# A change to a kernel

A Trainium2 kernel in Tile. Each change is traced through the code before it is run; then its result is given, and at the end why.

## The inputs

From the reference program:

~~~python
D_MODEL = 1024
BATCH = 1
SEQ = 1024
DEPTH = 2
CHUNK = 64
Q_BLOCK = 128
MLA_HEADS = 8
MLA_NOPE = 64
MLA_ROPE = 32
MLA_V = 64
Q_LORA = 384
KV_LORA = 256
ROPE_THETA = 10000.0
SB_HEADS = 8
SB_DIM = 64
C_HEADS = 16
C_DIM = 64
LEFT_CHUNKS = 8
BAND = (LEFT_CHUNKS + 1) * CHUNK
REL_CLIP = 256
D_FF = -(-8 * D_MODEL // (3 * 256)) * 256
EVEN_IN = Q_LORA + KV_LORA + MLA_ROPE + 3 * SB_HEADS * SB_DIM
MIX_EVEN = MLA_HEADS * MLA_V + SB_HEADS * SB_DIM
MIX_ODD = C_HEADS * C_DIM
N_EVEN = (DEPTH + 1) // 2
N_ODD = DEPTH // 2
RMS_EPS = 1e-6
kernel_name = "hybrid_mla_stickbreak_chunkband_encoder"
_drawn_inputs = setup_inputs
def setup_inputs(seed: int = 0) -> dict:
    key = jax.random.key(seed)
    ks = jax.random.split(key, 17)
    f32 = jnp.float32
    def nrm(k, shape, fan_in):
        return jax.random.normal(k, shape, f32) * (fan_in ** -0.5)
    def gain(k, shape):
        return 1.0 + 0.05 * jax.random.normal(k, shape, f32)
    return {
        "x": jax.random.normal(ks[0], (BATCH, SEQ, D_MODEL), f32),
        "ev_w_in": nrm(ks[1], (N_EVEN, D_MODEL, EVEN_IN), D_MODEL),
        "ev_g_cq": gain(ks[2], (N_EVEN, Q_LORA)),
        "ev_w_uq": nrm(ks[3], (N_EVEN, Q_LORA, MLA_HEADS * (MLA_NOPE + MLA_ROPE)), Q_LORA),
        "ev_g_ckv": gain(ks[4], (N_EVEN, KV_LORA)),
        "ev_w_ukv": nrm(ks[5], (N_EVEN, KV_LORA, MLA_HEADS * (MLA_NOPE + MLA_V)), KV_LORA),
        "ev_w_out": nrm(ks[6], (N_EVEN, MIX_EVEN, D_MODEL), MIX_EVEN),
        "od_w_qkv": nrm(ks[7], (N_ODD, D_MODEL, 3 * MIX_ODD), D_MODEL),
        "od_rel_bias": 0.1 * jax.random.normal(ks[8], (N_ODD, C_HEADS, 2 * REL_CLIP + 1), f32),
        "od_w_out": nrm(ks[9], (N_ODD, MIX_ODD, D_MODEL), MIX_ODD),
        "g_mix": gain(ks[10], (DEPTH, D_MODEL)),
        "g_ffn": gain(ks[11], (DEPTH, D_MODEL)),
        "w_gate": nrm(ks[12], (DEPTH, D_MODEL, D_FF), D_MODEL),
        "w_up": nrm(ks[13], (DEPTH, D_MODEL, D_FF), D_MODEL),
        "w_down": nrm(ks[14], (DEPTH, D_FF, D_MODEL), D_FF),
        "g_final": gain(ks[15], (D_MODEL,)),
    }
def setup_inputs(seed=0):
    import zlib
    import numpy as np
    out = dict(_drawn_inputs(seed))
    spreads = {}
    factors = {'ev_g_cq': 8.0, 'ev_g_ckv': 8.0, 'od_rel_bias': 31.517, 'g_ffn': 5.368}
    for name, (base, spread) in spreads.items():
        noise = np.random.default_rng([zlib.crc32(name.encode()), seed]).standard_normal(out[name].shape)
        drawn = base * np.exp(spread * noise) if base else spread * noise
        out[name] = __import__('jax').numpy.asarray(drawn.astype(out[name].dtype))
    for name, factor in factors.items():
        out[name] = (out[name] * factor).astype(out[name].dtype)
    return out
~~~

## The kernel

This version passes the check below. Parts that the changes do not touch are left out, as marked.

~~~python
# ... lines 1 to 3 stand in the diff
import concourse.tile as tile
from concourse import mybir
from concourse._compat import with_exitstack
F32 = mybir.dt.float32
F32R = mybir.dt.float32r
AF = mybir.ActivationFunctionType
ALU = mybir.AluOpType
AX = mybir.AxisListType
P = 128
S = 1024
D = 1024
KD = D // P
HALF = 512
FT = 22
GROUPS = [3, 3, 3, 2]
NEG = -(2.0 ** 100)
ZMAX = 88.0
MM_US = 0.216
HEAP = 60
LOADS = 4
AHEAD = 2
LAG = 2
# ... lines 26 to 32 stand in the diff
        self.u = [([], []), ([], [])]
        self.acc = [None, None]
        self.r = [None, None]
        self.rc = [None, None]
        self.ops = {x: [] for x in ("11", "21", "22", "t1", "t2", "t3", "t4")}
class Weight:
    def __init__(self, parts, per=HALF):
        self.parts, self.per = parts, per
    def at(self, c, n):
# ... lines 42 to 101 stand in the diff
        self.n = 0
        pool = lambda name, bufs, **k: ctx.enter_context(tc.tile_pool(name=name, bufs=bufs, **k))
        self.cp = pool("consts", 1)
        self.wp = pool("weights", 1)
        self.hp = pool("heap", HEAP)
        self.lp = pool("loads", LOADS)
        self.sp = pool("small", 4)
        self.ps = pool("psum", 1, space=bass.MemoryType.PSUM)
        self.dp = pool("spill", 1, space=bass.MemoryType.DRAM)
        self.pending = []
    def nm(self, s):
        self.n += 1
        return f"{s}{self.n}"
    @contextmanager
    def phase(self, name, temps):
        with self.tc.tile_pool(name=name, bufs=1) as self.tp:
            self.temps = temps
            yield
    def unit(self, dt=F32, shape=(P, HALF)):
        return self.hp.tile(list(shape), dt, tag="u", name=self.nm("u"))
    def load(self, src):
        t = self.lp.tile([P, HALF], F32, tag="ld", name=self.nm("ld"))
        self.nc.sync.dma_start(t, src)
        return t
    def tmp(self, role, dt=F32, shape=None):
        bufs, cols = self.temps[role]
        if shape is None:
            shape = (P, 2, HALF) if cols == 1024 else (P, cols)
        return self.tp.tile(list(shape), dt, tag=role, bufs=bufs, name=self.nm(role))
    def bank(self):
        return self.ps.tile([P, HALF], F32, tag="mm", bufs=2, name=self.nm("mm"))
    def banks(self):
        return self.ps.tile([P, 2, HALF], F32, tag="z", bufs=2, name=self.nm("z"))
    def out_bank(self):
        return self.ps.tile([P, HALF], F32, tag="o", bufs=2, name=self.nm("o"))
    def load_consts(self):
# ... lines 138 to 147 left out
        raw = self.tmp("f")
        nc.gpsimd.affine_select(out=raw[:, 0:P], in_=self.ones, pattern=[[-1, P]], compare_op=ALU.is_ge,
                                fill=0.0, base=0, channel_multiplier=1)
        nc.vector.memset(raw[:, P:2 * P], 1.0)
        nc.vector.memset(raw[:, 2 * P:], 0.0)
        self.masks = cp.tile([P, HALF], F32R, name="masks")
        nc.vector.tensor_copy(self.masks, raw)
        self.tri, self.carry_ones = self.masks[:, 0:P], self.masks[:, P:2 * P]
        self.zeros = self.masks[:, 2 * P:3 * P]
        self.negblk = cp.tile([4, 4], F32, name="negblk")
# ... lines 158 to 163 stand in the diff
        if eng[0] == "a":
            self.nc.scalar.copy(hi, src)
        else:
            self.eng(eng).tensor_copy(hi, src)
    def rest(self, eng, lo, src, hi):
        self.eng(eng).tensor_tensor(lo, src, hi.bitcast(F32), ALU.subtract)
    def split(self, src, hi, lo, eng_hi="act", eng_lo="pool"):
        self.round_to(eng_hi, hi, src)
        self.rest(eng_lo, lo, src, hi)
    def wtile(self, t, part, dt):
        if t:
            return self.tmp("v" + part, dt)
        return self.wp.tile([P, HALF], dt, tag="w" + part, bufs=4, name=self.nm("w" + part))
    def weight(self, src, n=1024, eng_hi="act", eng_lo="pool", into=None):
        parts = []
        for c in range(0, n, HALF):
            w = min(HALF, n - c)
            raw = self.wtile(0, "r", F32)
            hi, lo = into[c // HALF] if into else (self.wtile(0, "h", F32R), self.wtile(0, "l", F32R))
            self.nc.sync.dma_start(raw[:, :w], src[:, c:c + w])
            self.split(raw[:, :w], hi[:, :w], lo[:, :w], eng_hi, eng_lo)
            parts.append((hi, lo))
        return Weight(parts)
    def mm3(self, out, wh, wl, xh, xl, first, last, onto=False):
        mm = self.nc.tensor.matmul
        mm(out, wh, xh, start=first, stop=False, skip_group_check=onto)
        mm(out, wh, xl, start=False, stop=False, skip_group_check=onto)
        mm(out, wl, xh, start=False, stop=last, skip_group_check=onto)
    def dense(self, out, w, x, ks, m=P):
        for i, k in enumerate(ks):
            self.mm3(out, *w.at(k * m, m), x[0][k], x[1][k], i == 0, i == len(ks) - 1)
            yield 3 * MM_US
    def now(self, gen):
        for _ in gen:
            pass
    def square_sum(self, acc, t, eng="dve"):
        n = t.shape[-1]
        if acc is None:
            acc = self.unit()[:, :n]
# ... lines 203 to 210 left out
    def rstd(self, acc, dim, ps=None):
        nc = self.nc
        n = acc.shape[-1]
        ps = (self.out_bank() if ps is None else ps)[:, :n]
        nc.tensor.matmul(ps, self.ones, acc, start=True, stop=True)
        v, l, r = (self.unit()[:, :n] for _ in range(3))
        nc.scalar.activation(l, ps, AF.Ln, bias=self.eps, scale=1.0 / dim)
        nc.vector.tensor_scalar(v, ps, -0.5 / dim, -0.5e-6, ALU.mult, ALU.add)
        nc.scalar.activation(r, l, AF.Exp, scale=-0.5)
        nc.vector.tensor_tensor(v, v, r, ALU.mult)
        nc.vector.tensor_tensor(v, v, r, ALU.mult)
        nc.vector.scalar_tensor_tensor(r, v, 1.5, r, ALU.add, ALU.mult)
        return r
    def feed(self, s, hf, t, gi, eng="dve"):
        g = self.g[:, gi:gi + 1]
        hi, lo = self.unit(F32R), self.unit(F32R)
        self.nc.scalar.activation(hi, t, AF.Identity, scale=g)
# ... lines 228 to 230 left out
        s.acc[hf] = self.square_sum(s.acc[hf], t, eng)
    def close(self, s, hf, dim=D, columns=False):
        ps = self.out_bank()
# ... lines 234 to 245 left out
    def start(self, vts, proj):
# ... lines 247 to 252 left out
        def token_values(hf, k):
# ... lines 254 to 262 left out
            wh, wl = vw[k // 4].at(k % 4 * 256, 256)
            for r in range(4):
                ts = slice(r * P, (r + 1) * P)
                self.mm3(psv[hf][:, r // 2, r % 2 * 256:r % 2 * 256 + 256], s.u[hf][0][k][:, ts],
                         s.u[hf][1][k][:, ts], wh, wl, k == 0 and r % 2 == 0, k == KD - 1 and r % 2 == 1)
        def query_key(hf, k):
            if k == 0:
                psq[hf] = [self.bank(), self.bank()]
            for i in range(2):
                self.mm3(psq[hf][i], *qk[i].at(k * P, P), s.u[hf][0][k], s.u[hf][1][k], k == 0, k == KD - 1)
        def root(hf):
            pss[hf] = self.out_bank()
            s.r[hf] = self.rstd(s.acc[hf], D, pss[hf])
        def put(hf):
            for i in range(2):
                self.sb_put(i, psq[hf][i], s.r[hf], proj)
            self.columns(s, hf, pss[hf])
            for b in range(2):
                self.put_values(s, psv[hf][:, b, :], 4 * hf + 2 * b, 256, vts)
        events = [(8 * hf + k, token_values, hf, k) for hf in range(2) for k in range(KD)]
        events += [(8 * hf + k + (2.1, 4.1)[hf], query_key, hf, k) for hf in range(2) for k in range(KD)]
        events += [(7.9, root, 0), (10.2, put, 0), (15.2, root, 1), (99, put, 1)]
        for _, f, *args in sorted(events, key=lambda e: e[0]):
            f(*args)
        return s
    def spill(self, name):
        return [[self.dp.tile([P, HALF], F32, name=f"{name}{h}_{k}") for k in range(KD)] for h in range(2)]
    def out_loads(self, o_row, last, parts):
        for k in range(KD):
            if k != last:
                t, hi, lo = self.load(o_row[k]), self.unit(F32R), self.unit(F32R)
# ... lines 294 to 460 stand in the diff
            for m in range(KD):
                while hold and len(held) < min(m + 3, KD):
# ... lines 463 to 468 stand in the diff
            st.pop(0)()
            if st:
                keep.append(st)
        stages[0]()
        if len(stages) > 1:
            keep.append(list(stages[1:]))
        self.pending = keep
    def flush(self):
        while self.pending:
            keep = []
            for st in self.pending:
                st.pop(0)()
                if st:
                    keep.append(st)
            self.pending = keep
    def weave(self, attn, total, fill, cost):
        done = spent = 0.0
        for w in attn:
            done += w
            while spent < cost * done / total:
                got = next(fill, None)
                if got is None:
                    break
                spent += got
        for _ in fill:
            pass
    def values(self, wsrc, s, kper, nk, ng, vts, hfs):
# ... lines 496 to 500 left out
        for b0 in range(4 * hfs[0], 4 * hfs[-1] + 4, per):
            ps = self.bank()
            for b in range(per):
                hf, r = divmod(b0 + b, 4)
                ts = slice(r * P, (r + 1) * P)
                for k in range(nk):
                    wh, wl = ws[k // kper].at(k % kper * ncol, ncol)
# ... lines 508 to 530 left out
    def sb_put(self, i, ps, r, out):
# ... lines 532 to 537 left out
        up, down = slice(0, 64), slice(64, 128)
# ... lines 539 to 554 left out
        for hf in range(2):
# ... lines 556 to 559 left out
    def sb_step(self, p, hf, j, proj, vt, st, o_d):
# ... lines 561 to 564 left out
        ks = slice(r * P, (r + 1) * P)
        diag = kh == hf
        top = j == 4 * hf + 3
        c0 = r * P if diag else 0
        cs = slice(c0, HALF)
# ... lines 570 to 634 left out
        for hf in range(2):
# ... lines 636 to 642 left out
        self.cs, self.kc = [], []
        w = self.weight(a["w_c"][5], eng_lo="dve")
        for hf in range(2):
# ... lines 646 to 667 left out
        for hf in hfs:
# ... lines 669 to 682 left out
        for hf in hfs:
# ... lines 684 to 691 left out
    def mla_project(self, p, cq, ckv, out, role="c", hfs=(0, 1)):
# ... lines 693 to 708 left out
        qs, ks = proj
# ... lines 710 to 766 left out
        qs, ks = proj
# ... lines 768 to 814 left out
    def band_max(self, hf, proj, tq):
        nc = self.nc
        qs, ks = proj
        m2 = self.sp.tile([P, 2, 4, 2], F32, tag="m2", name=self.nm("m2"))
        for r in range(4):
            i = 4 * hf + r
            for kh in range(hf + 1):
                b0 = max(i - 4, 4 * kh)
                b1 = min(i, 4 * kh + 3)
                n = (b1 - b0 + 1) * P
                k0 = (b0 - 4 * kh) * P
# ... lines 826 to 837 left out
    def band_attend(self, p, hf, proj, tk, vt, o_d):
        nc = self.nc
        mm = nc.tensor.matmul
        qs, ks = proj
        st = {}
        order = [0, 1, 2, 3] if hf == 0 else [3, 4, 5, 6, 7, 2, 1, 0]
        for n, j in enumerate(order):
            kh, r = divmod(j, 4)
            bs = slice(r * P, (r + 1) * P)
            i0, i1 = max(j, 4 * hf), min(j + 4, 4 * hf + 3)
            cs = slice((i0 - 4 * hf) * P, (i1 - 4 * hf + 1) * P)
            xs = slice((i0 - j) * P, (i1 - j + 1) * P)
            def scores(ex, kh=kh, bs=bs, cs=cs, xs=xs):
# ... lines 851 to 854 left out
                nc.vector.tensor_tensor(ex[:, :, cs], z[:, :, cs], tk[:, :, xs], ALU.add)
                nc.scalar.activation(ex[:, :, cs], ex[:, :, cs], AF.Exp)
            self.soft_step(LAG, scores, cs, st, vt, j, n == 0, n == len(order) - 1, (o_d[hf], p, p == 7))
            yield 1.0 - 0.25 * (3 - i1 + i0)
    def with_max(self, steps, maxes, skip, every=1):
        for n, w in enumerate(steps):
            if n >= skip and (n - skip) % every == 0:
                next(maxes, None)
            yield w
        for _ in maxes:
            pass
    def chain(self, *gens):
        for g in gens:
            yield from g
    def free(self, gen):
        for _ in gen:
            yield 0.0
    def ending(self, gen):
        yield from gen
        self.flush()
    def mixer0(self, h_d):
        nc, a = self.nc, self.a
# ... lines 877 to 883 stand in the diff
            proj = ([[], []], [[], []], [])
            u = self.start(vts[0:2], proj)
            vgen = lambda w, g, hf: self.values(w, u, 4, KD, 1, vts[2 * g:2 * g + 2], hf)
            raw = [[[], []], [[], []]]
            cq, ckv = Stream(), Stream()
            va = [[] for _ in range(4)]
            mla = ([[], []], [[], []])
            def prepare():
                yield from self.mla_latent([0, 1, 2], u, raw)
                yield from self.with_max(self.mla_latent([3, 4], u, raw), self.mla_norm(0, raw, cq), 0, 4)
                for hf in range(2):
                    nc.vector.tensor_tensor(self.cs[hf], self.cs[hf], cq.r[hf], ALU.mult)
                queries = self.chain(*[self.mla_query(e, cq, mla[0][e], "f", (0, 1)) for e in range(2)])
                yield from self.with_max(queries, self.mla_norm(1, raw, ckv), 2, 2)
                yield from self.values([a["w_uv"][0]], ckv, 2, 2, 2, va, [0, 1])
                yield from self.mla_keys(0, ckv, mla[1], "f", (0, 1))
                yield from self.free(self.mla_max(0, mla))
            for p in range(4):
                nxt = ([[], []], [[], []], [])
# ... lines 903 to 911 left out
                proj = nxt
            for p in range(4):
                nxt = ([[], []], [[], []])
                first, second = (self.mla_attend(p, hf, mla, va[p], o_d) for hf in range(2))
                top = lambda hf: self.mla_max(hf, mla)
                if p < 3:
                    att = self.chain(self.with_max(first, top(1), 0), self.with_max(second, self.mla_max(0, nxt), 4))
                    fill, cost = self.mla_project(p + 1, cq, ckv, nxt), 13.0
                    if p == 2:
                        fill, cost = self.mla_project(3, cq, ckv, nxt, "c", [0]), 8.0
                    self.weave(att, 7.0, fill, cost)
                else:
                    o_p = [[None] * KD, [None] * KD]
                    first = self.with_max(first, self.out_loads(o_d[0], 3, o_p[0]), 0)
                    second = self.with_max(second, self.out_loads(o_d[1], 3, o_p[1]), 0)
                    fill = self.chain(self.mla_project(3, cq, ckv, mla, "c", [1]), self.free(top(1)))
                    self.weave(self.ending(first), 2.5, fill, 4.0)
                    o_p[0][3] = o_d[0][3]
# ... lines 930 to 943 stand in the diff
                                             vts[2 * g:2 * g + 2], hf)
            self.now(vgen(0, [0, 1]))
            new = lambda: ([[], []], [[], []])
            proj = new()
            self.now(self.band_project(0, u, proj))
            tq, tk = self.band_bias(0, "bias_q"), self.band_bias(0, "bias_k")
            self.now(self.band_max(0, proj, tq))
            for p in range(8):
                nxt, fill, cost, tqn, tkn = new(), iter(()), 0.0, None, None
                if p < 6:
                    fill = self.chain(self.band_project(p + 1, u, nxt), vgen(p // 2 + 1, [p % 2]))
                    cost = 28.0
                elif p == 6:
                    fill, cost = self.band_project(7, u, nxt, [0]), 16.0
                def late(p=p, nxt=nxt):
                    nonlocal tqn, tkn
                    tqn, tkn = self.band_bias(p + 1, "bias_q"), self.band_bias(p + 1, "bias_k")
                    yield from self.band_max(0, nxt, tqn)
                first, second = (self.band_attend(p, hf, proj, tk, vts[p], o_d) for hf in range(2))
                top = self.band_max(1, proj, tq)
                if p < 7:
                    self.weave(self.chain(self.with_max(first, top, 1), self.with_max(second, late(), 4)), 6.8,
                               fill, cost)
                else:
                    o_p = [[None] * KD, [None] * KD]
                    first = self.with_max(first, self.out_loads(o_d[0], 7, o_p[0]), 0)
                    second = self.with_max(second, self.out_loads(o_d[1], 7, o_p[1]), 0)
                    fill = self.chain(self.band_project(7, u, proj, [1]), self.free(top))
                    self.weave(self.ending(first), 2.5, fill, 8.0)
                    o_p[0][7] = o_d[0][7]
# ... lines 974 to 986 stand in the diff
            self.feed(nxt, hf, h, G_MIX1 + m)
            nc.sync.dma_start(h1_d[hf][m], h)
# ... lines 989 to 996 stand in the diff
            hf, cs = parts[n]
            r = self.rstd(acc[n], D)
            per = HALF // (cs.stop - cs.start)
            for k0 in range(0, KD, per):
                y = self.unit()
                for k in range(k0, k0 + per):
                    h = s.h[hf][k][:, cs]
                    eng = nc.vector if n == 2 and k % 3 != 1 else nc.gpsimd
                    eng.tensor_tensor(y[:, (k - k0) * (HALF // per):][:, :HALF // per], h, r, ALU.mult)
                nc.sync.dma_start(a["y"][hf, k0:k0 + per, :, cs].rearrange("k p c -> p k c"),
                                  y.rearrange("p (k c) -> p k c", k=per))
        def to_out(n, m):
            hf, cs = parts[n]
            h = s.h[hf][m][:, cs]
            acc[n] = self.square_sum(acc[n], h)
            nc.scalar.activation(h, h, AF.Identity, scale=self.g[:, G_FIN + m:G_FIN + m + 1])
            if n and m == 0:
                finish(n - 1)
# ... lines 1015 to 1021 stand in the diff
def _ktiles(w, cols):
    w = w[:, cols]
    kt = w.shape[0] // P
    return np.ascontiguousarray(w.reshape(kt, P, w.shape[1]).transpose(1, 0, 2)).reshape(P, -1)
def _mtiles(w, m=P):
    return np.stack([_ktiles(w, np.arange(i, i + m)) for i in range(0, w.shape[1], m)])
def _layout(i):
    out = {}
    xT = np.ascontiguousarray(i["x"][0].T)
    out["x"] = np.ascontiguousarray(xT.reshape(KD, P, 2, HALF).transpose(2, 0, 1, 3))
# ... lines 1032 to 1037 left out
    c.append(np.concatenate([rope, swap, rope, swap]))
# ... lines 1039 to 1057 left out
    out["w_out0"] = _mtiles(i["ev_w_out"][0])
# ... lines 1059 to 1065 left out
    out["w_out1"] = _mtiles(i["od_w_out"][0])
    out["w_gate"] = np.stack([_mtiles(i["w_gate"][l]) for l in range(2)])
    out["w_up"] = np.stack([_mtiles(i["w_up"][l]) for l in range(2)])
    w = np.stack([_mtiles(i["w_down"][l]) for l in range(2)])
    order, i0 = [], 0
# ... lines 1071 to 1110 left out
~~~

## The check

Each version is built for the chip and then run in the instruction-level simulator with its race detector on. The run must end, and the outputs must be finite and agree with the reference within bounds. A version can fail by a data race, a semaphore race, a deadlock, NaN or inf, wrong values, a read of memory that it has not written, or a refusal by the build. The simulator fills memory that was never written with NaN and refuses most reads of bytes that still belong to an earlier tile. Tile gives a tile its slot at its first write; tiles of one tag take their slots in the order in which the code first writes them, while other ready work may be reordered; a deadlock over slots is found when the kernel is built.

## Change 1, to the kernel above

~~~diff
--- before.py
+++ after.py
@@ -1,3 +1,4 @@
+from collections import defaultdict
 from contextlib import ExitStack, contextmanager
 import numpy as np
 import concourse.bass as bass
@@ -26,7 +27,8 @@
 G_MIX0, G_FFN0, G_MIX1, G_FFN1, G_FIN, G_CQ, G_CKV, G_N = 0, 8, 16, 24, 32, 40, 43, 45
 MIX0_TEMPS = {"a": (4, 1024), "b": (3, 1024), "c": (4, 1024), "f": (3, 512)}
 BAND_TEMPS = {"a": (3, 1024), "b": (2, 1024), "f": (2, 512), "bias": (3, 1280), "t": (2, 512), "y": (4, 512)}
-FFN_TEMPS = {"vr": (4, 512), "vh": (4, 512), "vl": (4, 512), "s": (4, 512), "e": (9, 512)}
+FFN_TEMPS = {"vr": (4, 512), "vh": (3, 512), "vl": (3, 512), "s": (4, 512), "e": (8, 512), "x": (3, 512)}
+HI, LO = 4, 3
 class Stream:
     def __init__(self):
         self.h = [[], []]
@@ -42,60 +44,70 @@
         hi, lo = self.parts[c // self.per]
         cs = slice(c % self.per, c % self.per + n)
         return hi[:, cs], lo[:, cs]
+class Pinned:
+    def __init__(self, tc, eng):
+        self.tc, self.eng = tc, eng
+    def __getattr__(self, name):
+        f = getattr(self.eng, name)
+        return lambda *a, **k: self.tc.keep_in_program_order(f(*a, **k))
+class PinnedCore:
+    def __init__(self, tc):
+        nc = tc.nc
+        self.sync = nc.sync
+        self.tensor, self.vector, self.scalar, self.gpsimd = (
+            Pinned(tc, e) for e in (nc.tensor, nc.vector, nc.scalar, nc.gpsimd))
 class Pair:
     def __init__(self, trunk, t, n, srcs):
         self.k, self.t, self.n = trunk, t, n
-        self.srcs, self.raw = srcs, {}
-    def load(self, *names):
-        for x in names:
-            self.raw[x] = self.k.wtile(self.t, "r", F32)
-            self.k.nc.sync.dma_start(self.raw[x][:, :self.n], self.srcs[x])
-    def sums(self):
-        self.load("21", "22")
-        tt, n, r = self.k.nc.vector.tensor_tensor, self.n, self.raw
-        cut = lambda x: x[:, :n]
-        r["s1"], r["s2"] = self.k.tmp("s"), self.k.tmp("s")
-        tt(cut(r["s1"]), cut(r["21"]), cut(r["22"]), ALU.add)
-        tt(cut(r["s2"]), cut(r["s1"]), cut(r["11"]), ALU.subtract)
-        tt(cut(r["21"]), cut(r["11"]), cut(r["21"]), ALU.subtract)
-        tt(cut(r["12"]), cut(r["12"]), cut(r["s2"]), ALU.subtract)
-        r["s3"], r["s4"] = r["21"], r["12"]
-    def operand(self, name):
-        if name in ("11", "12"):
-            self.load(name)
-        k, n = self.k, self.n
-        hi, lo = k.wtile(self.t, "h", F32R), k.wtile(self.t, "l", F32R)
-        k.split(self.raw[name][:, :n], hi[:, :n], lo[:, :n])
-        if name == "12":
-            self.sums()
-        return Weight([(hi, lo)])
+        self.srcs, self.raw, self.parts = srcs, {}, {}
+    def load(self, x, role=None):
+        self.raw[x] = self.k.tmp(role) if role else self.k.wtile(self.t, "r", F32)
+        self.k.nc.sync.dma_start(self.raw[x][:, :self.n], self.srcs[x])
+    def sum(self, x):
+        r = self.raw
+        if x in ("s1", "s2"):
+            r[x] = self.k.tmp("s")
+        else:
+            r[x] = r[{"s3": "21", "s4": "12"}[x]]
+        a, b, op = {"s1": ("21", "22", ALU.add), "s2": ("s1", "11", ALU.subtract), "s3": ("11", "21", ALU.subtract),
+                    "s4": ("12", "s2", ALU.subtract)}[x]
+        n = self.n
+        self.k.nc.vector.tensor_tensor(r[x][:, :n], r[a][:, :n], r[b][:, :n], op)
+    def hi(self, x):
+        t = self.k.wtile(self.t, "h", F32R)
+        self.parts[x] = [t, None]
+        self.k.nc.scalar.copy(t[:, :self.n], self.raw[x][:, :self.n])
+    def lo(self, x):
+        t = self.k.wtile(self.t, "l", F32R)
+        self.parts[x][1] = t
+        n = self.n
+        self.k.rest("dve", t[:, :n], self.raw[x][:, :n], self.parts[x][0][:, :n])
 class Seven:
-    USES = {"1": ("11", "11"), "2": ("12", "21"), "6": ("s2", "t2"), "5": ("s1", "t1"), "7": ("s3", "t3"),
-            "4": ("22", "t4"), "3": ("s4", "22")}
-    def __init__(self, trunk, make, moving, put):
-        self.k, self.make, self.moving, self.put = trunk, make, moving, put
-        self.pairs = None
-        self.y, self.z = [None, None], [None, None]
-    def step(self, p, t):
+    ORDER = "1256374"
+    USES = {"1": ("11", "11"), "2": ("12", "21"), "5": ("s1", "t1"), "6": ("s2", "t2"), "3": ("s4", "22"),
+            "7": ("s3", "t3"), "4": ("22", "t4")}
+    def __init__(self, trunk, pairs, moving, put):
+        self.k, self.pairs, self.moving, self.put = trunk, pairs, moving, put
+        self.when = {}
+        self.x, self.y, self.z = None, [None, None], [None, None]
+    def hi(self, p, t):
+        self.pairs[t].hi(self.USES[p][0])
+    def lo(self, p, t):
+        self.pairs[t].lo(self.USES[p][0])
+    def product(self, p, t):
         k = self.k
-        if self.pairs is None:
-            self.pairs = [self.make(i) for i in range(2)]
+        if self.x is None:
             self.x = k.banks()
-        a, b = self.USES[p]
-        w, xs = self.pairs[t].operand(a), self.moving(b)
         if p == "2":
             self.y[t] = k.out_bank()
         if p == "5":
             self.z[t] = k.bank()
-        ps = self.y[t] if p == "2" else self.z[t] if p in "53" else self.x[:, t, :]
+        a, b = self.USES[p]
+        w, xs = Weight([tuple(self.pairs[t].parts[a])]), self.moving[b]
+        self.ps = self.y[t] if p == "2" else self.z[t] if p in "53" else self.x[:, t, :]
         for i, (xh, xl) in enumerate(xs):
             wh, wl = w.at(i * P, P)
-            k.mm3(ps, wh, wl, xh, xl, p in "125" and i == 0, i == len(xs) - 1, p in "6743")
-        self.put(p, t, ps)
-    def run(self, products):
-        for p in products:
-            for t in range(2):
-                self.step(p, t)
+            k.mm3(self.ps, wh, wl, xh, xl, p in "125" and i == 0, i == len(xs) - 1, p in "6743")
 class Trunk:
     def __init__(self, ctx, tc, a):
         self.tc, self.nc, self.a = tc, tc.nc, a
@@ -158,6 +170,11 @@
         nc.vector.memset(self.negblk, -1.0)
         nc.gpsimd.affine_select(out=self.negblk, in_=self.negblk, pattern=[[1, 4]],
                                 compare_op=ALU.is_equal, fill=0.0, base=0, channel_multiplier=-1)
+    @contextmanager
+    def pinned(self):
+        nc, self.nc = self.nc, PinnedCore(self.tc)
+        yield
+        self.nc = nc
     def eng(self, e):
         return self.nc.gpsimd if e[0] == "p" else self.nc.vector
     def round_to(self, eng, hi, src):
@@ -294,167 +311,242 @@
                 self.split(t, hi, lo, "act", "pool" if k % 2 else "dve")
                 parts[k] = hi, lo
                 yield
-    def out_half(self, hf, w, parts, resid, goff, ks, s, h_d):
-        nc = self.nc
+    def out_half(self, hf, w, parts, resid, ks, s, h_d, early=0):
         o = [x[0] for x in parts], [x[1] for x in parts]
-        ahead = []
+        ahead, wts = [], []
         for m in range(KD):
             while len(ahead) < min(AHEAD, KD - m):
                 ahead.append(self.load(resid(hf, m + len(ahead))))
             x, h = ahead.pop(0), self.unit()
-            wt = self.weight(w[m])
+            while len(wts) < min(early + 1, KD - m):
+                wts.append(self.weight(w[m + len(wts)], eng_lo="dve" if early else "pool"))
             ps = self.bank()
-            yield from self.dense(ps, wt, o, ks)
-            nc.vector.tensor_tensor(h, ps, x, ALU.add)
-            nc.sync.dma_start(h_d[hf][m], h)
+            yield from self.dense(ps, wts.pop(0), o, ks)
+            self.nc.vector.tensor_tensor(h, ps, x, ALU.add)
+            self.nc.sync.dma_start(h_d[hf][m], h)
             s.h[hf].append(h)
             s.acc[hf] = self.square_sum(s.acc[hf], h)
-        if hf == 0:
-            self.blocks(s, hf, goff)
     def parted(self, t, eng="dve"):
         hi, lo = self.unit(F32R), self.unit(F32R)
         self.split(t, hi, lo, "act", eng)
         return hi, lo
-    def blocks(self, s, hf, goff):
-        nc, ops, u = self.nc, s.ops, s.h
-        tt = nc.vector.tensor_tensor
-        r = self.rstd(s.acc[hf], D)
-        n = KD // 2
+    def normal(self, s, hf, j, goff, r):
+        self.nc.vector.scalar_tensor_tensor(s.h[hf][j], s.h[hf][j], self.g[:, goff + j:goff + j + 1], r, ALU.mult, ALU.mult)
+    def blocks0(self, s, goff):
+        r = self.rstd(s.acc[0], D)
+        yield
+        for x, k0 in (("11", 0), ("21", KD // 2)):
+            for j in range(k0, k0 + KD // 2):
+                self.normal(s, 0, j, goff, r)
+                s.ops[x].append(self.parted(s.h[0][j]))
+                yield
+    def blocks1(self, s, goff):
+        tt, u, n, t2 = self.nc.vector.tensor_tensor, s.h, KD // 2, []
+        s.r[1] = self.rstd(s.acc[1], D)
+        yield
         for k in range(n):
-            for j in (k, k + n):
-                nc.vector.scalar_tensor_tensor(u[hf][j], u[hf][j], self.g[:, goff + j:goff + j + 1], r, ALU.mult, ALU.mult)
-            if hf:
-                a0, b0, a1, b1 = u[0][k], u[0][k + n], u[1][k], u[1][k + n]
-                tt(a0, a1, a0, ALU.subtract)
-                ops["22"].append(self.parted(b1, "pool"))
-                tt(a1, b1, a1, ALU.subtract)
-                tt(b1, b1, a0, ALU.subtract)
-                ops["t2"].append(self.parted(b1))
-                ops["t1"].append(self.parted(a0))
-                ops["t3"].append(self.parted(a1, "pool"))
-                tt(b0, b0, b1, ALU.subtract)
-                ops["t4"].append(self.parted(b0))
-            else:
-                ops["11"].append(self.parted(u[0][k]))
-                ops["21"].append(self.parted(u[0][k + n], "pool"))
-    def ffn(self, layer, s, goff, h_d, parts, hold, done):
+            self.normal(s, 1, k, goff, s.r[1])
+            tt(u[0][k], u[1][k], u[0][k], ALU.subtract)
+            s.ops["t1"].append(self.parted(u[0][k]))
+            yield
+        for k in range(n):
+            self.normal(s, 1, n + k, goff, s.r[1])
+            t2.append(self.unit())
+            tt(t2[k], u[1][n + k], u[0][k], ALU.subtract)
+            s.ops["t2"].append(self.parted(t2[k]))
+            yield
+        for k in range(n):
+            s.ops["22"].append(self.parted(u[1][n + k]))
+            yield
+        for k in range(n):
+            tt(u[1][k], u[1][n + k], u[1][k], ALU.subtract)
+            s.ops["t3"].append(self.parted(u[1][k]))
+            yield
+        for k in range(n):
+            tt(u[0][n + k], u[0][n + k], t2[k], ALU.subtract)
+            s.ops["t4"].append(self.parted(u[0][n + k]))
+            yield
+    def hidden(self, layer, i, s, spill, at, after):
         nc, a = self.nc, self.a
         tt = nc.vector.tensor_tensor
+        gate, h, kept = {}, {}, {}
+        def pair(t):
+            w = a[("w_gate", "w_up")[t]][layer]
+            return Pair(self, t, HALF, {x + y: w[2 * i + (x == "2"), :, (y == "2") * HALF:][:, :HALF]
+                                        for x in "12" for y in "12"})
+        def put(p, t, ps):
+            if p in "156":
+                c = kept[p, t] = self.lp.tile([P, HALF], F32, tag="ld", name=self.nm("ld")) if p == "1" else self.tmp("e")
+                nc.scalar.copy(c, ps)
+                return
+            name = {"2": "11", "3": "12", "7": "22", "4": "21"}[p]
+            if p == "4":
+                if t == 0:
+                    gate[name] = self.tmp("e")
+                    nc.scalar.activation(gate[name], ps, AF.Silu)
+                else:
+                    tt(gate[name], ps, gate[name], ALU.mult)
+                    h[name] = gate[name]
+                return
+            c = kept[{"2": "1", "3": "6", "7": "5"}[p], t]
+            tt(c, ps, c, ALU.add)
+            if t == 0:
+                nc.scalar.activation(c, c, AF.Silu)
+                gate[name] = c
+            else:
+                tt(c, c, gate[name], ALU.mult)
+                h[name] = c
+        sv = Seven(self, [pair(0), pair(1)], s.ops, put)
+        def sub(out, x, y):
+            def go():
+                h[out] = h[{"t1": "11", "t2": "22", "t3": "12", "t4": "21"}[out]]
+                tt(h[out], h[x], h[y], ALU.subtract)
+            return go
+        def hi(x):
+            def go():
+                kept[x] = self.tmp("x", F32R)
+                nc.scalar.copy(kept[x], h[x])
+                nc.sync.dma_start(spill[i][x][0], kept[x].bitcast(F32))
+            return go
+        def lo(x):
+            def go():
+                t = h[x].bitcast(F32R)
+                self.rest("dve", t, h[x], kept[x])
+                nc.sync.dma_start(spill[i][x][1], h[x])
+            return go
+        def raw(x):
+            return lambda: nc.sync.dma_start(spill[i][x][0], h[x])
+        def schedule():
+            q = sv.when["4", 1]
+            if len(spill[i]) == 4:
+                for x, n in (("11", sv.when["2", 1] + 1), ("12", sv.when["3", 1] + 1), ("22", q), ("21", q + 1)):
+                    at[n].append(hi(x))
+                    at[n + 1].append(lo(x))
+                return
+            for x, p in (("11", "2"), ("22", "7"), ("21", "4")):
+                after[sv.when[p, 1]].append(raw(x))
+            for n, x, y, z in ((-1, "t1", "12", "11"), (-1, "t3", "22", "12"), (1, "t2", "22", "t1"), (2, "t4", "21", "t2")):
+                at[q + n].append(sub(x, y, z))
+            for n, x in enumerate(("t1", "t2", "t3", "t4")):
+                at[q + 3 + n].append(hi(x))
+                at[q + 5 + n].append(lo(x))
+        sv.schedule = schedule
+        return sv
+    def down(self, layer, i0, c, rnd, ops, total):
+        nc, a = self.nc, self.a
+        c0, n = 2 * i0 * P, c * P
+        def pair(t):
+            m = 2 * (2 * rnd + t)
+            return Pair(self, t, n, {x + y: a["w_down"][layer, m + (x == "2"), :, c0 + (y == "2") * n:][:, :n]
+                                     for x in "12" for y in "12"})
+        def put(p, t, ps):
+            m = 2 * (2 * rnd + t)
+            h = total(*{"1": (0, m), "2": (0, m), "5": (1, m + 1), "7": (1, m + 1), "6": (1, m), "3": (1, m),
+                        "4": (0, m + 1)}[p])
+            nc.vector.tensor_tensor(h, ps, h, ALU.add)
+        sv = Seven(self, [pair(0), pair(1)], ops, put)
+        sv.schedule = lambda: None
+        return sv
+    def ffn(self, layer, s, rest, goff, h_d, parts, hold, done):
         npair = FT // 2
         plain = npair - GROUPS[-1]
-        names = lambda i: ("11", "21", "12", "22") if i >= plain else ("11", "21", "t2", "t1", "t3", "t4", "22")
-        spill = [{x: self.dp.tile([P, HALF], F32, name=f"f{layer}_{i}_{x}") for x in names(i)} for i in range(npair)]
-        def hidden(i):
-            gate = {}
-            h = {}
-            def make(t):
-                w = a[("w_gate", "w_up")[t]][layer]
-                return Pair(self, t, HALF, {x + y: w[2 * i + (x == "2"), :, (y == "2") * HALF:][:, :HALF]
-                                            for x in "12" for y in "12"})
-            def found(t, name, src, out):
-                if t == 0:
-                    nc.scalar.activation(out, src, AF.Silu)
-                    gate[name] = out
-                else:
-                    eng = nc.vector if name == "21" else nc.gpsimd
-                    eng.tensor_tensor(out, src, gate[name], ALU.mult)
-                    h[name] = out
-            kept = {}
-            def put(p, t, ps):
-                if p in "165":
-                    c = kept[p, t] = self.lp.tile([P, HALF], F32, tag="ld", name=self.nm("ld")) if p == "1" else self.tmp("e")
-                    nc.scalar.copy(c, ps)
-                if p in "23":
-                    c = kept["1" if p == "2" else "6", t]
-                    tt(c, ps, c, ALU.add)
-                    found(t, "11" if p == "2" else "12", c, c)
-                if p == "7":
-                    c = kept["5", t]
-                    tt(c, ps, c, ALU.add)
-                    found(t, "22", c, c)
-                if p == "4":
-                    found(t, "21", ps, self.tmp("e") if t == 0 else gate["21"])
-                if p == "3" and t == 1:
-                    if i < plain:
-                        for x, (y, op, v) in {"t1": ("12", ALU.subtract, "11"), "t2": ("22", ALU.subtract, "t1"),
-                                              "t3": ("22", ALU.subtract, "12"), "t4": ("21", ALU.subtract, "t2")}.items():
-                            h[x] = self.tmp("e")
-                            tt(h[x], h[y], h[v], op)
-                    for x in names(i):
-                        nc.sync.dma_start(spill[i][x], h[x])
-            return Seven(self, make, lambda b: s.ops[b], put)
+        raws = ("11", "21", "22")
+        spill = []
+        for i in range(npair):
+            names = ("11", "21", "12", "22") if i >= plain else raws + ("t1", "t2", "t3", "t4")
+            spill.append({x: [self.dp.tile([P, HALF], F32, name=f"f{layer}_{i}_{x}{e}")
+                              for e in range(1 if i < plain and x in raws else 2)] for x in names})
         hs = [[None] * KD, [None] * KD]
+        at, after = defaultdict(list), defaultdict(list)
         def total(hf, m):
             if hs[hf][m] is None:
                 hs[hf][m] = self.unit()
-                nc.sync.dma_start(hs[hf][m], h_d[hf][m])
+                self.nc.sync.dma_start(hs[hf][m], h_d[hf][m])
             return hs[hf][m]
-        def part(i, x, eng="dve"):
-            return self.parted(self.load(spill[i][x]), eng)
-        def cols(i0, c):
-            return 2 * i0 * P, c * P
-        def down(i0, c, rnd, ops):
-            c0, n = cols(i0, c)
-            def make(t):
-                m = 2 * (2 * rnd + t)
-                return Pair(self, t, n, {x + y: a["w_down"][layer, m + (x == "2"), :, c0 + (y == "2") * n:][:, :n]
-                                         for x in "12" for y in "12"})
-            def moving(b):
-                if b not in ops:
-                    ops[b] = [part(i, b) for i in range(i0, i0 + c)]
-                return ops[b]
-            kept = {}
-            def put(p, t, ps):
-                m = 2 * (2 * rnd + t)
-                add = lambda h, x, eng=nc.vector: eng.tensor_tensor(h, x, h, ALU.add)
-                if p in "16":
-                    kept[p, t] = self.tmp("e")
-                    nc.scalar.copy(kept[p, t], ps)
-                if p == "2":
-                    add(total(0, m), ps)
-                    add(total(0, m), kept["1", t], nc.gpsimd)
-                if p == "5":
-                    add(total(1, m + 1), ps)
-                if p == "7":
-                    add(total(1, m + 1), ps)
-                if p == "4":
-                    add(total(0, m + 1), ps)
-                if p == "3":
-                    add(total(1, m), ps)
-                    add(total(1, m), kept["6", t], nc.gpsimd)
-            return Seven(self, make, moving, put)
-        todo = [hidden(i) for i in range(npair)]
-        i0 = 0
-        for c in GROUPS[:-1]:
-            ops = {}
-            todo += [down(i0, c, rnd, ops) for rnd in range(2)]
-            i0 += c
-        todo[0].step("1", 0)
-        self.blocks(s, 1, goff)
+        def operand(i, x):
+            ts = []
+            for e in range(2):
+                ts.append(self.unit(F32R))
+                self.nc.sync.dma_start(ts[e].bitcast(F32), spill[i][x][e])
+            return tuple(ts)
+        for _ in range(KD):
+            next(rest)
+        with self.pinned():
+            todo = [self.hidden(layer, i, s, spill, at, after) for i in range(npair)]
+            prev, i0 = todo[-1], 0
+            groups = []
+            for c in GROUPS[:-1]:
+                ops = {x: [] for x in s.ops}
+                groups.append((prev, i0, c, ops))
+                todo += [self.down(layer, i0, c, rnd, ops, total) for rnd in range(2)]
+                prev, i0 = todo[-1], i0 + c
+            steps = [(sv, p, t) for sv in todo for p in Seven.ORDER for t in range(2)]
+            steps[4:18] = steps[14:18] + steps[4:14]
+            for n, (sv, p, t) in enumerate(steps):
+                sv.when[p, t] = n
+            self.arrange(todo, at, after)
+            for sv in todo:
+                sv.schedule()
+            for before, j0, c, ops in groups:
+                for p in Seven.ORDER:
+                    x, n = Seven.USES[p][1], before.when[p, 1]
+                    for k in range(c):
+                        i = j0 + k
+                        if x in raws:
+                            self.staged(at, after, n + 1 + k, spill[i][x][0], ops[x])
+                        else:
+                            after[n + 1].append(lambda i=i, x=x, ops=ops: ops[x].append(operand(i, x)))
+            first = groups[0][0].when
+            need = [x for m in (0, 4) for x in ((0, m), (0, m + 2), (1, m + 1), (1, m + 3), (1, m), (1, m + 2),
+                                                (0, m + 1), (0, m + 3))]
+            for n, who in enumerate(need):
+                k = first["1", 0] - 4 if n < 4 else first[Seven.ORDER[n // 2 - 2], 1] + 2
+                after[k].append(lambda who=who: total(*who))
+            c = GROUPS[-1]
+            last = {}
+            for x, p in (("11", "1"), ("21", "2"), ("12", "5"), ("22", "6")):
+                after[todo[-1].when[p, 1] + 2].append(
+                    lambda x=x: last.update({x: [operand(i, x) for i in range(i0, i0 + c)]}))
+            todo1 = self.blocks1(s, goff)
+            after[0].append(lambda: next(todo1))
+            for n, k in ((3, 1), (4, 1), (5, 1), (6, 1), (7, 2), (8, 2), (9, 2), (10, 2), (11, 2), (12, 2), (13, 2), (14, 2)):
+                at[n] += [lambda: next(todo1)] * k
+            def run(n):
+                if n >= 0:
+                    sv, p, t = steps[n]
+                    sv.product(p, t)
+                for f in at.pop(n, ()):
+                    f()
+                for f, d in ((Seven.hi, HI), (Seven.lo, LO)):
+                    if 0 <= n + d < len(steps):
+                        w, q, e = steps[n + d]
+                        f(w, q, e)
+                if n >= 0:
+                    sv.put(p, t, sv.ps)
+                for f in after.pop(n, ()):
+                    f()
+            lead = min(min(at), min(after), -HI)
+            k0 = KD * KD - KD + 2 * lead
+            b0 = self.blocks0(s, goff)
+            for k, _ in enumerate(rest):
+                if k % 4 == 2:
+                    next(b0, None)
+                if k >= k0 and lead < 0 and k % 2:
+                    run(lead)
+                    lead += 1
+            for n in range(lead, len(steps)):
+                run(n)
+            assert not after and not at, (dict(at), dict(after))
         s.h = hs
-        todo[0].step("1", 1)
-        todo[0].run("2")
-        todo[1].run("1")
-        for n, sv in enumerate(todo):
-            sv.run("657")
-            if n < len(todo) - 1:
-                todo[n + 1].run("12" if n else "2")
-            sv.run("43")
-        c = GROUPS[-1]
-        c0, n = cols(i0, c)
-        h1 = [[[], []], [[], []]]
-        for hf in range(2):
-            for x in range(2):
-                for i in range(i0, i0 + c):
-                    hi, lo = part(i, f"{x + 1}{hf + 1}")
-                    h1[hf][0].append(hi)
-                    h1[hf][1].append(lo)
+        nc, a = self.nc, self.a
+        c0 = 2 * i0 * P
+        h1 = [[[p[e] for x in "12" for p in last[f"{x}{hf + 1}"]] for e in range(2)] for hf in range(2)]
         wsrc = lambda m: a["w_down"][layer, m, :, c0:c0 + 2 * c * P]
         def add(w, hf, m, cs=slice(0, HALF)):
             ps = self.bank()[:, 0:cs.stop - cs.start]
             x = [t[:, cs] for t in h1[hf][0]], [t[:, cs] for t in h1[hf][1]]
             self.now(self.dense(ps, w, x, range(2 * c)))
-            tt(hs[hf][m][:, cs], ps, hs[hf][m][:, cs], ALU.add)
+            nc.vector.tensor_tensor(hs[hf][m][:, cs], ps, hs[hf][m][:, cs], ALU.add)
         self.use_exp_ln()
         held = []
         for n, (hf, cs) in enumerate(parts):
@@ -463,6 +555,38 @@
                     held.append(self.weight(wsrc(len(held)), 2 * c * P, into=[(self.unit(F32R), self.unit(F32R))]))
                 add(held[m] if hold else self.weight(wsrc(m), 2 * c * P), hf, m, cs)
                 done(n, m)
+    def staged(self, at, after, n, src, ops):
+        got = {}
+        def load():
+            got["raw"] = self.load(src)
+        def hi():
+            got["hi"] = self.unit(F32R)
+            self.nc.scalar.copy(got["hi"], got["raw"])
+        def lo():
+            t = self.unit(F32R)
+            self.rest("dve", t, got["raw"], got["hi"])
+            ops.append((got["hi"], t))
+        after[n].append(load)
+        at[n + 3].append(hi)
+        at[n + 4].append(lo)
+    def arrange(self, todo, at, after):
+        for t in range(2):
+            for n, sv in enumerate(todo):
+                w, pair = sv.when, sv.pairs[t]
+                sums = [("s1", "5"), ("s2", "6"), ("s4", "3"), ("s3", "7")]
+                for k, (x, p) in enumerate(sums):
+                    at[(w[p, t] - HI - 1) if n else k // 2 * 2 + t - 2].append(lambda x=x, pair=pair: pair.sum(x))
+                if n == 0:
+                    for x in ("11", "12", "21", "22"):
+                        after[-8 + t].append(lambda x=x, pair=pair: pair.load(x))
+                if n + 1 < len(todo):
+                    nx = todo[n + 1].pairs[t]
+                    if n == 0:
+                        for k, x in ((-6, "11"), (-4, "12"), (6, "22")):
+                            after[k + t].append(lambda x=x, nx=nx: nx.load(x, "e"))
+                    for k, x in ((w["7", t] - HI - 1, "11"), (w["3", t] - LO, "12"), (w["7", t] - LO, "21"),
+                                 (w["4", t] - LO, "22")):
+                        after[k].append(lambda x=x, nx=nx: nx.load(x))
     def step(self, *stages):
         keep = []
         for st in self.pending:
@@ -877,7 +1001,7 @@
         o_d = self.spill("o0_")
         out = Stream()
         ks = [4, 5, 6, 7, 0, 1, 2, 3]
-        half = lambda hf: self.out_half(hf, a["w_out0"], o_p[hf], lambda hf, m: a["x"][hf, m], G_FFN0, ks, out, h_d)
+        half = lambda hf, *e: self.out_half(hf, a["w_out0"], o_p[hf], lambda hf, m: a["x"][hf, m], ks, out, h_d, *e)
         with self.phase("mix0", MIX0_TEMPS):
             self.load_consts()
             vts = [[] for _ in range(4)]
@@ -930,14 +1054,13 @@
                     self.weave(self.ending(second), 6.5, half(0), 41.5)
                     o_p[1][3] = o_d[1][3]
                 mla = nxt
-            self.now(half(1))
-        return out
+        return out, half(1, 1)
     def mixer1(self, u, h_d, h2_d):
         a = self.a
         o_d = self.spill("o1_")
         out = Stream()
-        half = lambda hf: self.out_half(hf, a["w_out1"], o_p[hf], lambda hf, m: h_d[hf][m], G_FFN1,
-                                        list(range(KD)), out, h2_d)
+        half = lambda hf, *e: self.out_half(hf, a["w_out1"], o_p[hf], lambda hf, m: h_d[hf][m], list(range(KD)), out,
+                                            h2_d, *e)
         with self.phase("band", BAND_TEMPS):
             vts = [[] for _ in range(8)]
             vgen = lambda g, hf: self.values([a["w_v1"][2 * g], a["w_v1"][2 * g + 1]], u, 4, KD, 1,
@@ -974,13 +1097,12 @@
                     self.weave(self.ending(second), 5.0, half(0), 41.5)
                     o_p[1][7] = o_d[1][7]
                 proj, tq, tk = nxt, tqn, tkn
-            self.now(half(1))
-        return out
+        return out, half(1, 1)
     def run(self):
         nc, a = self.nc, self.a
         self.use_exp_ln()
         h_d, h1_d, h2_d = (self.spill(f"h{i}_") for i in range(3))
-        s = self.mixer0(h_d)
+        s, rest = self.mixer0(h_d)
         nxt = Stream()
         def to_mixer1(hf, m):
             h = s.h[hf][m]
@@ -989,8 +1111,8 @@
             if m == KD - 1:
                 self.close(nxt, hf, columns=True)
         with self.phase("ffn0", FFN_TEMPS):
-            self.ffn(0, s, G_FFN0, h_d, [(hf, slice(0, HALF)) for hf in range(2)], False, to_mixer1)
-        s = self.mixer1(nxt, h1_d, h2_d)
+            self.ffn(0, s, rest, G_FFN0, h_d, [(hf, slice(0, HALF)) for hf in range(2)], False, to_mixer1)
+        s, rest = self.mixer1(nxt, h1_d, h2_d)
         parts = [(0, slice(0, HALF)), (1, slice(0, HALF // 2)), (1, slice(HALF // 2, HALF))]
         acc = [None] * len(parts)
         def finish(n):
@@ -1015,7 +1137,7 @@
             if n == len(parts) - 1 and m == KD - 1:
                 finish(n)
         with self.phase("ffn1", FFN_TEMPS):
-            self.ffn(1, s, G_FFN1, h2_d, parts, True, to_out)
+            self.ffn(1, s, rest, G_FFN1, h2_d, parts, True, to_out)
 @with_exitstack
 def tile_trunk(ctx: ExitStack, tc: tile.TileContext, a):
     Trunk(ctx, tc, a).run()
~~~

### Trace

1. Hunks in the diff's order.
 - Import of `defaultdict`.
 - `FFN_TEMPS`: vh and vl 4 to 3, e 9 to 8, new x 3; `HI, LO = 4, 3`.
 - `Pinned`/`PinnedCore` wrap the four compute engines; `sync` stays bare.
 - `Pair`/`Seven`: load, sum, hi, lo and product become separate; order "1256374".
 - `pinned()`.
 - `out_half` gains `early`; `blocks` becomes `blocks0` and `blocks1`; `hidden`, `ffn` use `at`/`after` tables; spills hold hi/lo halves, except the raw 11, 21 and 22 of plain i.
 - `staged` (tag ld, heap) and `arrange` (tags wr, vr, s, e).
 - The mixers return `half(1, 1)` unfinished, outside their phase; `run` passes it on as `rest`.

2. Space. FFN temps were 4+4+4+4+9 = 25 tiles of 2 KiB; now 4+3+3+4+8+3 = 25. No growth.

3. Arithmetic. Bank x receives 1, 6, 7, 4; z receives 5, 3; y receives 2. `p in "125" and i == 0` starts each once. C11 = kept 1 + y. C12 = kept 6 (P1+P6) + z (P5+P3). C22 = kept 5 + x after 7. C21 = x after 4, with t4 = B21 - t2. In `down`, 1 and 2 go to (0,m), 5 and 7 to (1,m+1), 6 and 3 to (1,m), 4 to (0,m+1): the same sums. The last matmul of every product has stop=True, so `put` reads no open group, and `x[:, t, :]` gives each t its own bank.

4. Step numbers. 11 hidden and 6 down make 17*14 = 238. `steps[4:18] = steps[14:18] + steps[4:14]` gives hidden0 1:0,1; 2:2,3; 5:8,9; 6:10,11; 3:12,13; 7:14,15; 4:16,17, and hidden1 1:4,5; 2:6,7; 5:18,19; up to 4:26,27. Later base b: 1:b, 2:b+2, 5:b+4, 6:b+6, 3:b+8, 7:b+10, 4:b+12.

5. Does the lead-in fit `rest`? It yields 8*8 = 64; 8 are taken first, leaving k = 0..55. The lowest key is `after[-8]`, so lead = -8 and k0 = 56-16 = 40. Odd k from 41 to 55 are eight, running -8..-1. `blocks0` is called at k = 2, 6, ..., 54, 14 times for 9 yields, so 11 and 21 are complete at k = 34, before step 0. `blocks1` has 1+5*4 = 21 yields; calls are 1+4+8*2 = 21, so no StopIteration.

6. Are moving operands there? t1 at 3..6, used at 8; t2 at 7,8, used at 10; 22 at 9,10, used at 12; t3 at 11,12, used at 14; t4 at 13,14, used at 16. Closed by the table in `at[n] += ...`.

7. Is a raw weight overwritten too soon? General case, t=0: s1 at b-1, s2 at b+1, s4 (over 12) at b+3, s3 (over 21) at b+5. The lo of 12 is at b-1, before s4. Loads for the next: 11 at after[b+5], following s3 in `at`; 12 at b+5, following the lo of s4 in the same run; 21 at b+7, following lo s3; 22 at b+9, following lo 22. Four live fit wr/vr.
 For hidden0, s4 runs at[t] while lo 12 runs at -1+t: before it.
 Hidden1 reads 11 and 12 from e copies loaded at -6 and -4; hi at 0 and 2. Its s1 at 13 needs 21 (loaded at 11) and 22 (e copy from 6); the wr copy of 22 replaces the name only in after[13]. Closed.

8. Stationary tiles. hi for n+4 follows `product(n)`; with t=1 the live ones are n+2 and n+4, inside 3. On wh the last `self.weight` call falls at m=6, before k=40 is reached, and the first hi comes at k=49, in m=7, when weight 6's two slots are free. s holds four; the next s1 comes after the earlier ones' lo.

9. In-place spills. Plain i, q = when 4,1: t1 and t3 at q-1 in that order, t2 at q+1, t4 at q+2. Raw 11, 22 and 21 leave in `after` at their own puts, before the overwrite in each case (21 at after[q], t4 at q+2). 12 is not a raw name. hi at q+3..q+6, lo at q+5..q+8. Tag x: at q+5 the list is lo(t1), then hi(t3), so at most 3. Hidden8 beside hidden9: at b9+4 lo(t1), hi(t3), hi(11) leaves t2, t3, 11; at b9+5 lo(t2) precedes hi(t4), again 3. Three slots suffice.

10. Tag e, 8 slots. Worst is hidden0 against hidden1: t2, t3, t4 live until 23..25 while 18..21 add four: 7. The 22 copies at 6,7 with four kept tiles make 6. Closed.

11. Tag ld, 4 slots, is the tightest around hidden10. Writes relative to b: 0, 1, then staged 2, 3, 4, 4, 5, 6. Releases: 3, 5, 6, 7, 8, 8, 9, 10. The sixth write waits for the release at 5, its hi is at 7; the seventh for 6, hi at 8; the eighth for 7, hi at 9. Could the waiting load hold the spill DMA of h11 behind it? `PinnedCore` leaves `sync` bare, so the DMA that is ready may go first, and no pinned instruction before the release needs the waiting load. No cycle.

12. Heap, 60. End of `rest`: s.h 16, o 16, ops 16 and a couple of scratch units, about 50. After o goes: 32, t1 adds 8 (plus r), t2 adds 12 and frees u0[k], giving 48; 22 gives 56; t3 and t4 are two in, two out with peak 57; end 56. At hidden10's base-4, `total` loads 4: exactly 60. Each product then frees 8 before 2 totals (none after the seventh) and 6 operand units: end 16+42 = 58. The last group takes 4 per freed 6. Fits, with no slot spare.

13. Leftover names: the lambdas for `last` read `i0` = 9 and `c` = 2, final by then; `spill[9]`, `spill[10]` hold two halves for all four names. All keys fall inside 0..237, so the assert holds. `h1` order is row block then i, as in the old code.

14. PSUM slots. y is read at its own put; hidden1's y at 6,7 follows 2,3. `rstd` takes its out_bank in after[0], before y. z is freed at put 3, before the next 5. Two x pairs: hidden2 at 28 needs hidden0's, finished at 17. Closed.

15. Does pinning make a cycle? `hidden`, `down`, `rstd`, `mm3`, `dense` and `out_half` take `self.nc` inside the `with`. Program order on the pinned engines is itself a valid order, since the slot counts above close without needing a later pinned instruction, except for the ld loads of step 11, which wait on the bare `sync` queue.

16. F32R operands from DRAM: `ts[e].bitcast(F32)` keeps the DMA from casting, and the bytes were written by a ScalarE copy or a VectorE subtract into F32R. The bits survive.

17. Does `half(1, 1)` read a tile of the closed phase? Its weights come from `wp`, its residuals from `lp`, and `out_loads` gives units from `hp`. The exception is `o_p[1][3] = o_d[1][3]` (and 7), a pair written in the left-out soft-attention lines; its pool is not printed, so nothing is claimed. `keep_in_program_order` is likewise not shown. `square_sum` already ran under the FFN temps in `to_out`.

18. Weighing. No printed line breaks a value, a slot count or an order. The riskiest new access is the heap at exactly 60 together with the ld backlog; they are closed by the product freeing 8 units before `after` adds any, and by the lo of step b+6 preceding the hi of b+8. The remaining doubt is the pool of the last attention output pair. The forecast is a pass.

Verdict before the run: it passes the check (chance of passing: 79 in 100).

### Result

The version passed the check. It also gave the right result on a Trainium2 chip.

## Why change 1 passed

A near version deadlocked:

~~~text
DeadlockException: Deadlock detected!
Tile u2340_10888 (needed by I-10889, InstDMACopy from kernel.py::470) is waiting for a slot of tag 'u' of pool 'heap' (bufs=60); all of that tag's slots are held by u1951_9365, u1952_9367, u1953_9369, u1954_9371, u1983_9526, u1984_9528, u2000_9587, u2001_9589, u2023_9658, u2024_9660, u2042_9724, u2043_9726, u2053_9777, u2054_9779, u2070_9837, u2071_9839, u2204_10378, u2205_10380, u2206_10382, u2207_10384, u2208_10386, u2209_10388, u2220_10429, u2221_10431, u2222_10433, u2223_10435, u2224_10437, u2225_10439, u2286_10729, u2287_10731, u2288_10733, u2289_10735, u2296_10768, u2302_10781, u2303_107 [cut]
[cut]
~~~

From that version to this one:

~~~diff
--- before.py
+++ after.py
@@ -488,7 +488,7 @@
             for sv in todo:
                 sv.schedule()
-            for prev, j0, c, ops in groups:
+            for before, j0, c, ops in groups:
                 for p in Seven.ORDER:
-                    x, n = Seven.USES[p][1], prev.when[p, 1]
+                    x, n = Seven.USES[p][1], before.when[p, 1]
                     for k in range(c):
                         i = j0 + k
@@ -506,5 +506,5 @@
             last = {}
             for x, p in (("11", "1"), ("21", "2"), ("12", "5"), ("22", "6")):
-                after[prev.when[p, 1] + 2].append(
+                after[todo[-1].when[p, 1] + 2].append(
                     lambda x=x: last.update({x: [operand(i, x) for i in range(i0, i0 + c)]}))
             todo1 = self.blocks1(s, goff)
~~~

The riskiest place was the heap, 60 slots of tag `u`. In the last down phase 16 running totals stay live and each group of three holds 7 × 3 × 2 = 42 operand units: 58 in all. The final group adds 4 × 2 × 2 = 16 more, so it may load only as group-2 operands die. `after[todo[-1].when[p, 1] + 2]` keys it to the last round, base 224: at 227, 229, 231 and 233, each load of 4 follows the release of 6, and no further operands are fetched.

In the near version the loop `for prev, j0, c, ops in groups` rebinds `prev`, which ends as `groups[2][0]`, the second round of group 1, base 196. The same loads then fall at 199, 201, 203 and 205, while group 2 is also replacing group 1 six for six. Counted with group 2 refilled, the first extra 4 raises 58 to 62, and all of them to 74; in step order, with 12 extra units in, the count first passes 60 at step 204. The slots are freed only by later products, whose stationary copies pinning keeps in program order behind `staged` copies, and those come after the waiting DMA in the order of first writes. The message reports exactly tag `u`, `bufs=60`, all held, with a waiting `InstDMACopy` from line 470; counted back from the hunk header, where line 488 is `for sv in todo:`, that is the `dma_start` in `operand`. Renaming to `before` and using `todo[-1]` removes the early load. The deciding rule is the task's first-write slot rule and the code's counts, confirmed by the message.

The trace in hindsight. The forecast was right. Step 12 decided it: "exactly 60", then 58, and "The last group takes 4 per freed 6", all of which recount. It gave no step numbers for that last load and did not note that `todo[-1]` is what places it; step 13 checked only `i0` and `c`. A false step is step 13, "All keys fall inside 0..237". Keys begin at -8, as step 5 had found; `lead` starts there, so the assert still holds. Steps 15 and 17 rested on unseen code: `keep_in_program_order` and the pool of the last attention pair. The pass settles both doubts for the simulator, and the chip run gave the right result.

To carry over. When loads are scheduled by step number against a nearly full slot pool, evaluate the base object of each key after any loop that could rebind its name, then recount live slots at the resulting steps.
